# A change to a kernel

A Trainium2 kernel in Tile. Each change is traced through the code before it is run; then its result is given, and at the end why.

## The inputs

From the reference program:

~~~python
D_MODEL = 1024
BATCH = 1
SEQ = 1024
DEPTH = 2
CHUNK = 64
Q_BLOCK = 128
N_MIXERS = 2
N_A = (DEPTH + 1) // 2
N_B = DEPTH // 2
MLA_HEADS = 8
MLA_NOPE = 128
MLA_ROPE = 64
MLA_V = 128
MLA_Q_RANK = 384
MLA_KV_RANK = 256
MLA_IN = MLA_Q_RANK + MLA_KV_RANK + MLA_ROPE
ROPE_THETA = 10000.0
DIFF_HEADS = 8
DIFF_HEAD_DIM = 64
DIFF_V = 2 * DIFF_HEAD_DIM
DIFF_IN = 3 * DIFF_HEADS * 2 * DIFF_HEAD_DIM
D_FF = -(-8 * D_MODEL // (3 * 256)) * 256
ALPHA = (2 * DEPTH) ** 0.25
BETA = (8 * DEPTH) ** -0.25
LN_EPS = 1e-5
RMS_EPS = 1e-6
NEG_BIG = -1e30
kernel_name = "hybrid_mla_diffattn_deepnorm_encoder"
_drawn_inputs = setup_inputs
def setup_inputs(seed: int = 0) -> dict:
    key = jax.random.key(seed)
    ks = jax.random.split(key, 24)
    n = jax.random.normal
    f = jnp.float32
    d = D_MODEL
    return {
        "x": n(ks[0], (BATCH, SEQ, d), f),
        "mla_w_in": n(ks[1], (N_A, d, MLA_IN), f) * d ** -0.5,
        "mla_g_q": 1.0 + 0.02 * n(ks[2], (N_A, MLA_Q_RANK), f),
        "mla_g_kv": 1.0 + 0.02 * n(ks[3], (N_A, MLA_KV_RANK), f),
        "mla_w_uq": n(ks[4], (N_A, MLA_Q_RANK, MLA_HEADS * (MLA_NOPE + MLA_ROPE)), f) * MLA_Q_RANK ** -0.5,
        "mla_w_ukv": n(ks[5], (N_A, MLA_KV_RANK, MLA_HEADS * (MLA_NOPE + MLA_V)), f) * MLA_KV_RANK ** -0.5,
        "mla_w_o": n(ks[6], (N_A, MLA_HEADS * MLA_V, d), f) * (MLA_HEADS * MLA_V) ** -0.5 * BETA,
        "diff_w_in": n(ks[7], (N_B, d, DIFF_IN), f) * d ** -0.5,
        "diff_lam_q1": 0.1 * n(ks[8], (N_B, DIFF_HEAD_DIM), f),
        "diff_lam_k1": 0.1 * n(ks[9], (N_B, DIFF_HEAD_DIM), f),
        "diff_lam_q2": 0.1 * n(ks[10], (N_B, DIFF_HEAD_DIM), f),
        "diff_lam_k2": 0.1 * n(ks[11], (N_B, DIFF_HEAD_DIM), f),
        "diff_g_sub": 1.0 + 0.02 * n(ks[12], (N_B, DIFF_V), f),
        "diff_w_o": n(ks[13], (N_B, DIFF_HEADS * DIFF_V, d), f) * (DIFF_HEADS * DIFF_V) ** -0.5 * BETA,
        "ln_mix_g": 1.0 + 0.02 * n(ks[14], (DEPTH, d), f),
        "ln_mix_b": 0.02 * n(ks[15], (DEPTH, d), f),
        "ffn_w_gu": n(ks[16], (DEPTH, d, 2 * D_FF), f) * d ** -0.5,
        "ffn_w_down": n(ks[17], (DEPTH, D_FF, d), f) * D_FF ** -0.5 * BETA,
        "ln_ffn_g": 1.0 + 0.02 * n(ks[18], (DEPTH, d), f),
        "ln_ffn_b": 0.02 * n(ks[19], (DEPTH, d), f),
    }
def setup_inputs(seed=0):
    import zlib
    import numpy as np
    out = dict(_drawn_inputs(seed))
    spreads = {}
    factors = {'mla_g_q': 8.0, 'mla_g_kv': 8.0, 'diff_lam_k1': 8.0, 'diff_lam_q2': 8.0, 'diff_g_sub': 8.0}
    for name, (base, spread) in spreads.items():
        noise = np.random.default_rng([zlib.crc32(name.encode()), seed]).standard_normal(out[name].shape)
        drawn = base * np.exp(spread * noise) if base else spread * noise
        out[name] = __import__('jax').numpy.asarray(drawn.astype(out[name].dtype))
    for name, factor in factors.items():
        out[name] = (out[name] * factor).astype(out[name].dtype)
    return out
~~~

## The kernel

This version passes the check below. Parts that the changes do not touch are left out, as marked.

~~~python
import itertools
import math
from contextlib import ExitStack
import concourse.bass as bass
import concourse.tile as tile
from concourse import mybir
from concourse._compat import with_exitstack
F32 = mybir.dt.float32
F32R = mybir.dt.float32r
AF = mybir.ActivationFunctionType
ALU = mybir.AluOpType
PSUM = bass.MemoryType.PSUM
DRAM = bass.MemoryType.DRAM
P = 128
S = 1024
D = 1024
NTB = S // P
KD = D // P
H = 8
# ... lines 20 to 26 left out
ALPHA = 4.0 ** 0.25
# ... lines 28 to 35 left out
LAST_ORDER = (6, 7, 4, 5, 2, 3, 0, 1)
# ... lines 37 to 69 left out
):
    nc = tc.nc
    V, A, G, T = nc.vector, nc.scalar, nc.gpsimd, nc.tensor
# ... lines 73 to 79 left out
    wp = ctx.enter_context(tc.tile_pool(name="wp", bufs=3))
    big = ctx.enter_context(tc.tile_pool(name="big", bufs=5))
    ps, ps_bufs, ps_stack = None, None, None
    def banks(name, bufs):
# ... lines 84 to 87 left out
        ps = ps_stack.enter_context(tc.tile_pool(name=name, bufs=1, space=PSUM, reuse_waits="tile"))
    banks("ps0", PS_BUFS_A)
    dr = ctx.enter_context(tc.tile_pool(name="dr", bufs=1, space=DRAM))
# ... lines 91 to 94 left out
    def f32(t):
        return t.bitcast(F32)
    def big_tile(name, dt=F32R):
        return big.tile([P, 2, 1024], dt, tag="big", name=name)
    def ps_s(name):
        return ps.tile([P, 512], F32, tag="s", bufs=ps_bufs[0], name=name)
    def ps_m(name):
        return ps.tile([P, 512], F32, tag="m", bufs=ps_bufs[1], name=name)
    def ps_t(name):
# ... lines 104 to 106 left out
    def small(name, n=1):
        return sp.tile([P, 2], F32, tag="small", name=name, bufs=22)[:, :n]
    def load_w(src, cols, name, hi=None, lo=None, eng=None, raw=None, ins=False):
        if raw is None:
            raw = wp.tile([P, 1024], F32, tag="wr", bufs=2, name=f"r_{name}")
        nc.sync.dma_start(raw[:, :cols], src)
        if hi is None:
            hi = wp.tile([P, 1024], F32R, tag="wh", name=f"h_{name}")
            lo = wp.tile([P, 1024], F32R, tag="wl", name=f"l_{name}")
# ... lines 116 to 136 left out
    def layer_norm(z, sums, junk, y, g, b, name, dst, n=1):
        nmu = small(f"nmu_{name}", 2)
        V.tensor_scalar(nmu[:, 0:1], sums[:, 0:1], sums[:, 1:2], -1.0 / (32 * D), ALU.add, ALU.mult)
        V.tensor_scalar(nmu[:, 1:2], sums[:, 0:1], sums[:, 1:2], -1.0 / D, ALU.add, ALU.mult)
        ssq = small(f"ssq_{name}", 2)
        squares = [
            A.activation(
                junk[i], z[:, i * 512:(i + 1) * 512], AF.Square,
                bias=nmu[:, 0:1], scale=1.0 / 32, accum_out=ssq[:, i:i + 1],
            )
            for i in range(2)
        ]
        centred = V.scalar_tensor_tensor(y, z, nmu[:, 1:2], g, ALU.add, ALU.mult)
        ve = small(f"ve_{name}")
        V.tensor_scalar(ve, ssq[:, 0:1], ssq[:, 1:2], LN_EPS, ALU.add, ALU.add)
        rs = small(f"rs_{name}")
        scaled = G.tensor_tensor(rs, ve, mhalf[:, 0:1], ALU.pow)
        for i in range(n):
            c = slice(i * D // n, (i + 1) * D // n)
            V.scalar_tensor_tensor(y[:, c], y[:, c], rs, b[:, c], ALU.mult, ALU.add)
            nc.sync.dma_start(dst[:, c], y[:, c])
        return squares[0].ins, centred.ins, scaled.ins
# ... lines 159 to 176 left out
    def softmax_block(lp, q_pass, s_bias, i, scale, name, sm=None):
# ... lines 178 to 191 left out
        whole = sm is None
# ... lines 193 to 200 left out
    def transpose_block(ptp, pts, l, i, name):
        qc = (i % 2) * P
        for jq in range(i // 4 + 1):
# ... lines 204 to 208 left out
            for jp in range(2 * jq, 2 * jq + (nj + 1) // 2):
# ... lines 210 to 212 left out
                        ptp.tile([P, 2, 256], F32R, tag=f"pt{c}", name=f"pt{c}_{name}_{jp}") for c in "hl"
                    )
                src = pt[:, (jp % 2) * 256:(jp % 2) * 256 + n * P].rearrange("p (j q) -> p j q", j=n)
# ... lines 216 to 218 left out
    def pv_group(pts, g, v_of, name):
        po = ps_o(f"o_{name}")
        nj = 2 * g + 2
        for j in range(nj):
# ... lines 223 to 225 left out
            first, last = j == 0, j == nj - 1
# ... lines 227 to 246 left out
    def out_proj(side, w_o, o_dram, x_src, x_dst, lng, lnb, xo):
        with tc.tile_pool(name="op0", bufs=2, side=side, reuse_waits="tile") as pool:
            g = bcast_row(pool, lng, D, "mg0", "g")
            b = bcast_row(pool, lnb, D, "mb0", "b")
            wo = []
            for h in range(H):
# ... lines 253 to 262 left out
                raw = wp.tile([P, 1024], F32, tag="wr", bufs=2, name=f"r_wo0_{h}")
                nc.sync.dma_start(raw, w_o[h])
                wo.append(dst)
                if h == H - 2:
                    behind(A.copy(dst[0], raw).ins, ends["exp"])
                    behind(G.tensor_tensor(dst[1], raw, f32(dst[0]), ALU.subtract).ins, ends["norm"])
            prev = None
            for tb in LAST_ORDER:
                nm = f"a0_{tb}"
                of = pool.tile([P, H, P], F32, tag="of", name=f"of_{nm}", bufs=2)
                src = o_dram[tb // 2][:, :, (tb % 2) * P:(tb % 2) * P + P]
                nc.sync.dma_start(of, src.rearrange("h p q -> p h q"))
                ot = pool.tile([P, 2, D], F32R, tag="oh", name=f"oh_{nm}").rearrange("p a (h q) -> p a h q", h=H)
                oh, ol = ot[:, 0], ot[:, 1]
                first = tb == LAST_ORDER[0]
                for hs in (slice(0, 4), slice(4, 8)) if first else (slice(0, 8),):
                    i = A.copy(oh[:, hs], of[:, hs]).ins
                    j = V.tensor_tensor(ol[:, hs], of[:, hs], f32(oh[:, hs]), ALU.subtract).ins
                    if first:
                        behind(i, ends["pth"])
                        behind(j, ends["ptl"])
                if first:
                    behind(A.copy(wo[-1][0], raw).ins, i)
                    behind(V.tensor_tensor(wo[-1][1], raw, f32(wo[-1][0]), ALU.subtract).ins, j)
                zy = pool.tile([P, 2, D], F32, tag="zy", name=f"zy_{nm}")
                z, y = zy[:, 0], zy[:, 1]
                nc.sync.dma_start(z, x_src[tb * P:(tb + 1) * P, :])
                sums = small(f"sum_{nm}", 2)
                junk = []
                for nh in range(2):
                    c = slice(nh * 512, nh * 512 + 512)
                    m = (ps_m if nh == 0 else ps_t)(f"zp_{nm}_{nh}")
                    junk.append(m)
                    mm3(m, [(oh[:, h, :], ol[:, h, :], wo[h][0][:, c], wo[h][1][:, c]) for h in range(H)])
                    V.scalar_tensor_tensor(
                        z[:, c], z[:, c], ALPHA, m, ALU.mult, ALU.add, accum_out=sums[:, nh:nh + 1]
                    )
                if tb == LAST_ORDER[-1]:
                    y = big_tile(f"y_{nm}", F32)[:, 0]
                layer_norm(z, sums, junk, y, g, b, nm, x_dst[tb * P:(tb + 1) * P, :])
                if prev is not None:
                    raw_x(prev[1], xo, prev[0], f"a0_{prev[0]}")
# ... lines 305 to 407 stand in the diff
        c = slice((tb % 4) * P, (tb % 4) * P + P)
        pvs = []
        for kh in range(2):
            pt = ps_s(f"xTp_{name}_{kh}")
            for k in range(4):
                tr(pt[:, k * P:(k + 1) * P], y[:, (4 * kh + k) * P:(4 * kh + k + 1) * P])
            pv = pt.rearrange("p (k t) -> p k t", k=4)
            pvs.append(pv)
            if tb >= 4:
                hi, lo = (t[:, :, c] for t in xo[kh, 0])
                A.copy(hi, pv)
                V.tensor_tensor(lo, pv, f32(hi), ALU.subtract)
                A.copy(xo["r", kh, 0][:, :, c], pv)
        if tb < 4:
            b11, b12, b21, b22 = (xo["r", k, t][:, :, c] for k in range(2) for t in range(2))
            V.tensor_tensor(b12, pvs[0], b11, ALU.subtract)
            A.copy(b22, pvs[1])
            V.tensor_tensor(b11, b22, pvs[0], ALU.subtract)
            V.tensor_tensor(b21, b21, pvs[1], ALU.subtract)
            V.tensor_tensor(b21, b21, b12, ALU.add)
    def new_x(pools, name):
        xo = {}
        for kh in range(2):
            xo[kh, 0] = [
                pools[0].tile([P, 4, 512], F32R, tag=f"x{p}{kh}", name=f"x{p}{kh}_{name}", bufs=1) for p in "hl"
            ]
        for tag, pool, keys in (("ra", pools[1], ((1, 0), (1, 1))), ("rb", pools[2], ((0, 0), (0, 1)))):
            for kh, th in keys:
                xo["r", kh, th] = pool.tile([P, 4, 512], F32, tag=tag, name=f"xr{kh}{th}_{name}", bufs=2)
        return xo
    def split(dst, src, eng):
        hi, lo = dst
        A.copy(hi, src)
        return eng.tensor_tensor(lo, src, f32(hi), ALU.subtract).ins
    turns = {"op": 0}
    def op_unit(src, eng, name, tags=("wh", "wl"), pool=None):
        tag = tags[turns["op"] % len(tags)]
        turns["op"] += 1
        where = wp if tag in ("wh", "wl") else pool
        t = where.tile([P, 2, 512], F32R, tag=tag, name=f"op_{name}", bufs=6 if pool is where else 3)
        turns["last"] = split((t[:, 0], t[:, 1]), src, eng)
        return t
    def swap(side):
        return "left" if side == "right" else "right"
    def ffn(side, xo, xst, pending, layer, x_src, x_dst, lng, lnb, next_x, spare=()):
        nm = f"f{layer}"
        h_dr = [dr.tile([7, P, 4, 512], F32, name=f"h_dr{layer}_{g}") for g in range(3)]
        xst[2].close()
        st = ExitStack()
        pool = st.enter_context(tc.tile_pool(name=f"ff{layer}", bufs=1, side=side, reuse_waits="tile"))
        pool4 = st.enter_context(tc.tile_pool(name=f"ft{layer}", bufs=1, side=swap(side), reuse_waits="tile"))
# ... lines 459 to 466 left out
        def product(o, w, x, first):
            for k in range(4):
                kc = slice(k * P, (k + 1) * P)
                for a, b in ((0, 0), (0, 1), (1, 0)):
                    T.matmul(
                        o, w[:, a, kc], x[b][:, k, :], start=(first and k == 0 and (a, b) == (0, 0)),
                        stop=(k == 3 and a == 1), skip_group_check=True,
                    )
        def load(n):
            if n in r or n >= NFF:
                return
            r[n] = big_tile(f"gr{layer}_{n}", F32).rearrange("p a (b c) -> p (a b) c", b=2)
            nc.sync.dma_start(r[n], w_gu[layer, order[n]])
# ... lines 480 to 482 left out
            t = wp.tile([P, 2, 512], F32, tag="wr", name=f"gp{layer}_{n}", bufs=2)
# ... lines 484 to 487 left out
        def prepare(n, pr):
# ... lines 489 to 493 left out
            a11, a12, a21, a22 = (r[n][:, i] for i in range(4))
# ... lines 495 to 500 left out
            s3 = None
            if pr == "7":
                s3 = wp.tile([P, 2, 512], F32, tag="wr", name=f"s3_{layer}_{n}", bufs=2)[:, 0]
                V.tensor_tensor(s3, a22, a11, ALU.subtract)
            src, eng = {
# ... lines 506 to 508 left out
            eng = V if n < 2 else eng
            ops[n, pr] = op_unit(src, eng, f"g{layer}_{n}_{pr}")
        def consume(n, pr):
            w, nm_ = ops.pop((n, pr)), f"{layer}_{n}"
            if pr in "12":
# ... lines 514 to 518 left out
                p1, g0 = p1g0(n)
# ... lines 520 to 538 left out
            p1, g0 = p1g0(n)
# ... lines 540 to 546 left out
                    V.tensor_tensor(u3, u3, acc[n, "cs"][0], ALU.add)
# ... lines 548 to 585 left out
        load(0)
        load(1)
# ... lines 588 to 590 left out
        r11, r12, r21, r22 = (xo["r", k, t] for k, t in ((0, 0), (0, 1), (1, 0), (1, 1)))
        xs = {}
        for key, where in (("t2", pool), ("t1", pool), ("b22", pool), ("t3", pool), ("t4", pool4)):
            xs[key] = [
                where.tile([P, 4, 512], F32R, tag=f"{key}{p}", name=f"{key}{p}_{nm}") for p in "hl"
            ]
        def part(key, k, src, eng):
            split([t[:, k] for t in xs[key]], src[:, k], eng)
# ... lines 599 to 604 left out
        load_pre(4, V)
        for k in range(4):
            part("b22", k, r22, V)
        load_pre(5, V)
        gates(4)
        load(2)
        for u in stream[:2]:
            prepare(*u)
        for k in range(4):
            V.tensor_tensor(r22[:, k], r22[:, k], r12[:, k], ALU.subtract)
            part("t2", k, r22, V)
        for u in stream[2:ahead]:
            prepare(*u)
        for k in range(4):
            part("t3", k, r11, V)
        for k in range(4):
            part("t4", k, r21, V)
        for i, u in enumerate(stream):
# ... lines 623 to 630 stand in the diff
        st = ExitStack()
        pool = st.enter_context(tc.tile_pool(name=f"fd{layer}", bufs=1, side=side, reuse_waits="tile"))
        stx = ExitStack()
        poolh = stx.enter_context(tc.tile_pool(name=f"fh{layer}", bufs=2, side=swap(side), reuse_waits="tile"))
        poolx = stx.enter_context(tc.tile_pool(name=f"fx{layer}", bufs=1, side=swap(side), reuse_waits="tile"))
        z, sums = {}, {}
        lo_half, hi_half = slice(0, 512), slice(512, 1024)
        groups = ((0, 4), (4, 8), (8, 11))
        tags = ("wh", "o", "wl", "o")
        tt = {
            j: poolx.tile([P, 2, 512], F32, tag=f"tt{j}", name=f"tt{layer}_{j}")
            for j in (range(11) if swap(side) == "left" else reversed(range(11)))
        }
        chain, in_order, banks_read = [], [], []
        def load_down(dst, src):
            i = nc.sync.dma_start(dst, src).ins
            if in_order:
                behind(i, chain[-1])
            chain.append(i)
        def from_h(s, name, tags=tags, late=False):
            for gi, (j0, j1) in enumerate(groups):
                r = poolh.tile([P, 4, 512], F32, tag="rawh", name=f"rh{layer}_{name}_{gi}")
                load_down(r[:, :j1 - j0], h_dr[gi][s, :, :j1 - j0, :])
                for j in range(j0, j1):
                    t = op_unit(r[:, j - j0], V, f"h{layer}_{name}_{j}", tags, pool)
                    if late and j > 1:
                        behind(turns["last"], banks_read[-1])
                    yield t
        def w_block(kh, cs, name):
            for gi, (j0, j1) in enumerate(groups):
                r = big_tile(f"rw{layer}_{name}_{gi}", F32).rearrange("p a (b c) -> p (a b) c", b=2)
                src = w_dn[layer, 11 * kh + j0:11 * kh + j1, :, cs].rearrange("f p c -> p f c")
                load_down(r[:, :j1 - j0], src)
                for j in range(j0, j1):
                    yield r[:, j - j0]
        def unit(src, name, eng=G, tags=tags):
            return op_unit(src, eng, f"w{layer}_{name}", tags, pool)
# ... lines 668 to 697 left out
        def step(o, h, w, tb, first, last):
            c = slice(tb * P, (tb + 1) * P)
            for a, b_ in ((0, 0), (0, 1), (1, 0)):
                T.matmul(
                    o, h[:, a, c], w[:, b_], start=(first and (a, b_) == (0, 0)), stop=(last and a == 1),
                    skip_group_check=True,
                )
        def whole(o, hs, ws, first):
# ... lines 706 to 708 left out
        def rows(half, tb):
            return tb + 4 - 4 * half
        def added(half, cs, o, tb, acc=None, scale=1.0):
            n = rows(half, tb)
            banks_read.append(V.scalar_tensor_tensor(
                z[n][:, cs], z[n][:, cs], scale, o, ALU.mult, ALU.add,
                **({} if acc is None else {"accum_out": sums[n][:, acc:acc + 1]}),
            ).ins)
        def finish(tb, junk, y=None):
            y = z[tb] if y is None else y
            return layer_norm(z[tb], sums[tb], junk, y, g, b, f"{nm}_{tb}", x_dst[tb * P:(tb + 1) * P, :],
                              2 if next_x is None and tb == 3 else 1)
# ... lines 721 to 724 left out
        early = 3
        for tb in range(4):
            z[tb] = pool.tile([P, D], F32, tag="zd", name=f"z{layer}_{tb}", bufs=4)
        hs, ws = from_h(0, "1"), b11()
        with tc.high_priority(100):
            hs, ws = (itertools.chain([next(x) for _ in range(early)], x) for x in (hs, ws))
        x4, y4 = accumulators("x", "x"), accumulators("y", "y")
        whole(x4, hs, ws, True)
        for tb in range(4, 8):
# ... lines 734 to 737 left out
        hs = from_h(3, "5")
        hs = itertools.chain([next(hs)], hs)
        for tb in (4, 5, 6, 7, 0, 1, 2, 3):
# ... lines 741 to 765 left out
        def last(t):
            added(1, lo_half, y4[t], t, 0)
            finish(t, [y4[t], y4[t]])
        new, rest, normed = None, [], []
        if next_x is None:
            hs, ws = [], []
            for h, w in zip(from_h(2, "4", late=True), t4()):
                hs.append(h)
                ws.append(w)
                for t in range(2):
                    step(y4[t], h, w, t, False, len(hs) == 11)
            stx.close()
            last(0)
            last(1)
            for t in range(2, 4):
                for j in range(11):
                    step(y4[t], hs[j], ws[j], t, False, j == 10)
                last(t)
        else:
            gb = big_tile(f"gb_{nm}", F32)
            for i, src in enumerate((lng, lnb)):
                nc.gpsimd.dma_start(gb[:, i], src.partition_broadcast(P))
            whole(y4, from_h(2, "4", ("o",)), t4(), False)
            stx.close()
            new = next_x()
            with tc.high_priority(60):
                for t in range(4, 8):
                    to_xT(z[t], new, t, f"{nm}_{t}", (ps_s, ps_s))
            yb = [big_tile(f"y_{nm}_{i}", F32) for i in range(2)]
            junk = wp.tile([P, 2, 512], F32, tag="wr", name=f"junk_{nm}", bufs=2)
            for t in range(4):
                y = yb[t // 2][:, t % 2]
                V.scalar_tensor_tensor(
                    y[:, lo_half], z[t][:, lo_half], 1.0, y4[t], ALU.mult, ALU.add, accum_out=sums[t][:, 0:1]
                )
                A.copy(y[:, hi_half], z[t][:, hi_half])
            for t in range(4):
                y = yb[t // 2][:, t % 2]
                normed.append(layer_norm(
                    y, sums[t], [junk[:, 0], junk[:, 1]], y, gb[:, 0], gb[:, 1], f"{nm}_{t}",
                    x_dst[t * P:(t + 1) * P, :],
                ))
                rest.append(lambda t=t, y=y: to_xT(y, new, t, f"{nm}_{t}", (ps_t, ps_s)))
# ... lines 809 to 815 stand in the diff
    krp = ast.enter_context(tc.tile_pool(name="krp", bufs=1))
    lat2 = [big_tile("ck_hi"), krp.tile([P, 2, S], F32R, tag="cklo", name="ck_lo")]
    kr1, kr2 = lat2[0][:, 1], lat2[1][:, 1]
    def lat(p, k, t0, n):
        if k < 4:
            return lat4[p][t0 // 512][:, k, t0 % 512:t0 % 512 + n]
        return lat2[p][:, 0, t0:t0 + n]
    early = ast.enter_context(tc.tile_pool(name="a1e", bufs=1))
    ba, cos, sin = (early.tile([P, S], F32, tag=n, name=n) for n in ("ba", "cos", "sin"))
    with tc.tile_pool(name="a0", bufs=2, side="right") as pool:
        xs, win = {}, []
        def load_x(tb, k0=0, k1=KD):
            if tb not in xs:
                xs[tb] = [
                    pool.tile([P, D], dt, tag=tag, name=f"{tag}_{tb}", bufs=2 if tag == "x" else 3)
                    for dt, tag in ((F32, "x"), (F32R, "xh"), (F32R, "xl"))
                ]
            c = slice(k0 * P, k1 * P)
            xt, xh, xl = (t[:, c] for t in xs[tb])
            nc.sync.dma_start(xt, xt_in[tb, :, c])
            A.copy(xh, xt)
            V.tensor_tensor(xl, xt, f32(xh), ALU.subtract)
        def load_w_in(k, n=1):
            hi = pool.tile([P, 704], F32R, tag=f"wih{k}", name=f"wih{k}", bufs=1)
            lo = pool.tile([P, 704], F32R, tag=f"wil{k}", name=f"wil{k}", bufs=1)
            raw = pool.tile([P, 704], F32, tag="wraw", name=f"wraw{k}", bufs=5)
            win.append((hi, lo))
            if n == 1:
                _, j = load_w(w_in_a[k], 704, f"win{k}", hi, lo, G if k > 2 and k % 2 else V, raw, True)
                return j
            for c in (slice(0, 384), slice(384, 704)):
                nc.sync.dma_start(raw[:, c], w_in_a[k][:, c])
                A.copy(hi[:, c], raw[:, c])
                V.tensor_tensor(lo[:, c], raw[:, c], f32(hi[:, c]), ALU.subtract)
# ... lines 850 to 860 left out
        with tc.issue_after(third):
            kt = pool.tile([P, NTB, P], F32, tag="kt", name="kt", bufs=1)
# ... lines 863 to 865 left out
        def project(tbs):
            ms = [(ps_m(f"hq{tb}"), ps_t(f"hk{tb}")) for tb in tbs]
            for k in range(KD):
                kc = slice(k * P, (k + 1) * P)
                wh, wl = win[k]
# ... lines 871 to 878 left out
        def latents(tb, hq, hk):
            junk = pool.tile([P, 384], F32, tag="junk", name=f"junk{tb}")
# ... lines 881 to 899 left out
        def turn_c(tb, cn):
            hf, c, tcs = tb // 4, slice((tb % 4) * P, (tb % 4) * P + P), slice(tb * P, tb * P + P)
            for k0, nk, dst in ((0, 4, [t[hf][:, :, c] for t in lat4]), (4, 2, [t[:, :, tcs] for t in lat2])):
# ... lines 903 to 905 left out
                src = pc[:, :nk * P].rearrange("p (k t) -> p k t", k=nk)
# ... lines 907 to 917 left out
        for tb, cn in done:
            turn_c(tb, cn)
    gs, nlam = cst[:, 16:17], cst[:, 24:25]
# ... lines 921 to 924 left out
        t = wp.tile([P, 5, 64], F32, tag="wr", name="lv", bufs=2)
        for i, src in enumerate((lam_q1, lam_k1, lam_q2, lam_k2)):
# ... lines 927 to 934 left out
    with ast as st:
        pool = st.enter_context(tc.tile_pool(name="a1", bufs=2, reuse_waits="tile"))
        vp = st.enter_context(tc.tile_pool(name="a1v", bufs=12, side="right", reuse_waits="tile"))
        lp = st.enter_context(tc.tile_pool(name="a1l", bufs=4, side="right", reuse_waits="tile"))
        ptp = st.enter_context(tc.tile_pool(name="a1p", bufs=5, side="right", reuse_waits="tile"))
        for t, src in ((cos, c_cos), (sin, c_sin), (ba, c_bias_a)):
            nc.sync.dma_start(t, src)
        vt, qr, qn, kn, wts, lt, pts = {}, {}, {}, {}, {}, {}, {}
        def q_rope(pr, hf):
            if hf == 0:
                wts["p", pr] = load_w(w_a2[pr], 896, f"wa2_{pr}")
            wh, wl = wts["p", pr]
            t0 = hf * 512
            hs = slice(t0, t0 + 512)
# ... lines 949 to 965 left out
        def values(pr, tb):
            wh, wl = wts["p", pr]
# ... lines 968 to 978 left out
        def q_nope(h, hf):
            if hf == 0:
                wts["h", h] = load_w(w_a1[h], 640, f"wa1_{h}")
            wh, wl = wts["h", h]
# ... lines 983 to 991 left out
        def k_nope(h, hf):
            wh, wl = wts["h", h]
# ... lines 994 to 997 left out
            hs = slice(t0, t0 + 512)
# ... lines 999 to 1003 left out
        def score_a(h, i):
            hf, c = i // 4, slice((i % 4) * P, (i % 4) * P + P)
# ... lines 1006 to 1012 left out
            ends["norm"] = G.tensor_scalar(l[:, :n], l[:, :n], r, 1.0, ALU.mult, ALU.mult).ins
            lt[h, i] = l
        def turn_a(h, i):
            transpose_block(ptp, pts.setdefault((h, i // 2), {}), lt.pop((h, i)), i, f"a{h}_{i}")
        def mix_a(h, g):
            hc = slice((h % 2) * P, (h % 2) * P + P)
            po = pv_group(pts.pop((h, g)), g, lambda j: tuple(v[:, hc] for v in vt[h // 2, j]), f"a{h}_{g}")
            ob = vp.tile([P, 256], F32, tag="ob", name=f"ob{h}_{g}", bufs=2)
            A.copy(ob, po[:, :256])
            nc.sync.dma_start(o_dr[0][g][h], ob)
        fill = {}
        def at(slot, fn, *args):
            fill.setdefault(slot, []).append(lambda: fn(*args))
        for fn, args in ((q_rope, (0, 0)), (q_nope, (0, 0)), (k_nope, (0, 0))):
            at(-1, fn, *args)
        for slot, tbs in ((0, (0, 1)), (2, (2, 3)), (3, (4, 5)), (4, (6, 7))):
            for tb in tbs:
                at(slot, values, 0, tb)
        at(0, q_rope, 0, 1)
        at(0, q_nope, 0, 1)
        at(1, k_nope, 0, 1)
        for h in range(1, H):
            b = 8 * (h - 1)
            if h % 2 == 0:
                at(b + 2, q_rope, h // 2, 0)
                for slot, tb in ((3, 0), (4, 1), (6, 2), (7, 3), (8, 4), (8, 5), (9, 6), (11, 7)):
                    at(b + slot, values, h // 2, tb)
                at(b + 7, q_rope, h // 2, 1)
            at(b + 1, q_nope, h, 0)
# ... lines 1042 to 1047 stand in the diff
    def x_pools(name, side):
        stacks = [ExitStack() for _ in range(3)]
        pools = [
            x.enter_context(tc.tile_pool(name=f"{n}{name}", bufs=1, side=side, reuse_waits="tile"))
            for x, n in zip(stacks, ("xo", "xa", "xb"))
        ]
        return new_x(pools, name), stacks + [pools[1]]
    xst, wts = ExitStack(), {}
    def next_x():
        pool = xst.enter_context(tc.tile_pool(name="xp0", bufs=1, side="right", reuse_waits="tile"))
        wts["v", 0] = [load_w(w_b_v[0, kh], 1024, f"wbv0_{kh}") for kh in range(2)]
# ... lines 1059 to 1072 stand in the diff
        lp = st.enter_context(tc.tile_pool(name="b1l", bufs=5, reuse_waits="tile"))
        pool = st.enter_context(tc.tile_pool(name="b1", bufs=2, reuse_waits="tile"))
        ptp = st.enter_context(tc.tile_pool(name="b1p", bufs=4, reuse_waits="tile"))
        bb = pool.tile([P, S], F32, tag="bb", name="bb", bufs=1)
        nc.sync.dma_start(bb, c_bias_b)
        vt, lt, pts, sqs, q_slot = {}, {}, {}, {}, {}
        qt = [big_tile(f"bq{j}") for j in range(2)]
        kt = [big_tile(f"bk{j}") for j in range(2)]
        ob = big_tile("bo", F32)
        q_hi = [qt[0][:, 0], qt[0][:, 1], qt[1][:, 0]]
        q_lo = [qt[1][:, 1]] + [pool.tile([P, S], F32R, tag=f"ql{j}", name=f"ql{j}", bufs=1) for j in range(2)]
        for ql in q_lo:
            for mp in range(2):
                b = slice(64 - mp * 64, 128 - mp * 64)
                z = bb[b, :512]
                i = G.tensor_tensor(ql[b, mp * 512:mp * 512 + 512], z, z, ALU.subtract).ins
                behind(i, normed[-1][2])
        def values_b(pr, tb):
# ... lines 1091 to 1093 left out
            hf, c = tb // 4, slice((tb % 4) * P, (tb % 4) * P + P)
            m = ps_m(f"bv{pr}_{tb}")
# ... lines 1096 to 1103 left out
            i = A.copy(vh, m[:, :256])
            j = V.tensor_tensor(vl, m[:, :256], f32(vh), ALU.subtract)
            vt[pr, tb] = (vh, vl)
            return i.ins, j.ins
        def proj_b(h, which, hf):
            if (which, h) not in wts:
                wts[which, h] = load_w(w_b_qk[h, which], 1024, f"wb{h}_{which}")
            wh, wl = wts[which, h]
            hs = slice(hf * 512, hf * 512 + 512)
# ... lines 1113 to 1160 left out
        def last_rows(tb):
# ... lines 1162 to 1168 left out
        def norm_b2(h, g0=0, g1=4):
            parts = []
# ... lines 1171 to 1179 left out
            if h < H - 2:
                for g in range(g0, g1):
                    nc.sync.dma_start(o_dr[1][g][h], o_rows(h, g))
        fill = {}
        def at(slot, fn, *args):
            fill.setdefault(slot, []).append(lambda: fn(*args))
        def table():
            tc.keep_in_program_order(A.add_instruction(mybir.InstLoadActFuncSet(
                name=nc.get_next_instruction_name(), act_func_set_id=6, engine=mybir.EngineType.Activation)))
        def first_values():
            for tb in range(4, 8):
                out_of_banks = values_b(0, tb)
                if tb < 7:
                    for i, j in zip(normed[tb - 3], out_of_banks):
                        behind(i, j)
        at(-1, first_values)
        at(-1, rest[0])
        at(-1, proj_b, 0, 0, 1)
        for tb in range(4):
            for fn in rest[tb + 1:tb + 2]:
                at(-1, fn)
            at(-1, values_b, 0, tb)
        at(-1, proj_b, 0, 0, 0)
        at(-1, proj_b, 0, 1, 0)
        at(-1, proj_b, 0, 1, 1)
        at(-1, table)
        for h in range(1, H):
            b = 8 * (h - 1)
            for j, slot in enumerate((2, 3, 5, 6) if h < H - 1 else (1, 2, 3, 5)):
                at(b + slot, proj_b, h, j // 2, j % 2 if h < H - 1 else 1 - j % 2)
            if h % 2 == 0:
                for slot, tb in ((1, 0), (3, 1), (6, 2), (7, 3), (8, 4), (9, 5), (10, 6), (13, 7)):
                    at(b + slot, values_b, h // 2, tb)
        for h in range(H - 1):
            at(8 * h + 9, norm_b, h)
            at(8 * h + 10, norm_b2, h)
        at(8 * H - 6, norm_b, H - 1, 3, 4)
# ... lines 1217 to 1234 stand in the diff
    xo, stacks = x_pools("m1", "left")
    pending = proj[0].rest(ln_mix_g[1], ln_mix_b[1], xo)
    banks("ps4", PS_BUFS)
    ffn("right", xo, stacks, pending, 1, xs_dr[2], out, ln_ffn_g[1], ln_ffn_b[1], None)
    ps_stack.close()
def kernel(**inputs):
    import numpy as np
    import concourse.bacc as bacc
    from concourse.bass_utils import run_bass_kernel_spmd
    a = {k: np.asarray(v) for k, v in inputs.items()}
    f = np.float32
    def cc(v):
        return np.ascontiguousarray(v)
    w_uq = a["mla_w_uq"][0].reshape(NQ, P, H, 192)
    w_ukv = a["mla_w_ukv"][0].reshape(NKV, P, H, 256)
    w_a1 = np.concatenate(
        [
            w_uq[..., :128].transpose(2, 1, 0, 3).reshape(H, P, NQ * P),
# ... lines 1253 to 1269 left out
    c_cos = np.concatenate([cos.T] * 4, axis=0)
    c_sin = np.concatenate([sin.T, -sin.T] * 2, axis=0)
# ... lines 1272 to 1308 left out
    dram, args = {}, []
    for name, v in arrays.items():
        v = cc(v)
        dram[f"in_{name}"] = v
        args.append(nc.dram_tensor(f"in_{name}", v.shape, mybir.dt.from_np(v.dtype), kind="ExternalInput").ap())
    args.append(nc.dram_tensor("out_0_dram", (S, D), F32, kind="ExternalOutput").ap())
# ... lines 1315 to 1318 left out
~~~

## The check

Each version is built for the chip and then run in the instruction-level simulator with its race detector on. The run must end, and the outputs must be finite and agree with the reference within bounds. A version can fail by a data race, a semaphore race, a deadlock, NaN or inf, wrong values, a read of memory that it has not written, or a refusal by the build. The simulator fills memory that was never written with NaN and refuses most reads of bytes that still belong to an earlier tile. Tile gives a tile its slot at its first write; tiles of one tag take their slots in the order in which the code first writes them, while other ready work may be reordered; a deadlock over slots is found when the kernel is built.

## Change 1, to the kernel above

~~~diff
--- before.py
+++ after.py
@@ -305,103 +305,149 @@
                 prev = (tb, y)
         return lambda: raw_x(prev[1], xo, prev[0], f"a0_{prev[0]}")
     class OutProj:
-        HEADS = H - 2
-        def __init__(self, side, w_dr, o_dram, o_here, x_src, x_dst, scale):
+        ROWS = (2, 3, 0, 1)
+        def __init__(self, side, w_dr, o_dram, raws, more, whole, here, x_src, x_dst):
             self.st = ExitStack()
-            self.pool = self.st.enter_context(tc.tile_pool(name="op1", bufs=2, side=side, reuse_waits="tile"))
-            self.o_dram, self.o_here, self.x_src, self.x_dst, self.scale = o_dram, o_here, x_src, x_dst, scale
-            self.oh, self.z, self.sums, self.m = {}, {}, {}, {}
-            for tb in LAST_ORDER[:2]:
-                self.of(tb)
-            self.wo = []
-            for h in range(H):
-                if h < self.HEADS:
-                    t = self.pool.tile([P, 2, D], F32, tag=f"wo{h}", name=f"wo1_{h}", bufs=1)
-                    nc.sync.dma_start(t, w_dr[h])
-                    t = t.bitcast(F32R)
-                    self.wo.append((t[:, 0], t[:, 1]))
-                else:
-                    t = [wp.tile([P, D], F32, tag=f"w{p}", name=f"w{p}o1_{h}") for p in "hl"]
-                    for p in range(2):
-                        nc.sync.dma_start(t[p], w_dr[h][:, p])
-                    self.wo.append([x.bitcast(F32R) for x in t])
-        def of(self, tb):
-            nm, n = f"a1_{tb}", self.HEADS
-            k = LAST_ORDER.index(tb)
-            first = k < 2
-            of = (wp if k < 4 else self.pool).tile(
-                [P, H, P], F32, tag="wr" if k < 4 else f"z{LAST_ORDER[k % 2]}", name=f"of_{nm}", bufs=2 if k < 4 else 1,
-            )[:, :n]
-            src = self.o_dram[tb // 2][:n, :, (tb % 2) * P:(tb % 2) * P + P]
-            nc.sync.dma_start(of, src.rearrange("h p q -> p h q"))
-            if tb == LAST_ORDER[0]:
-                hl = [wp.tile([P, D], F32R, tag=f"w{p}", name=f"o{p}_{nm}") for p in "hl"]
+            self.pool = self.st.enter_context(tc.tile_pool(name="op1", bufs=1, side=side, reuse_waits="tile"))
+            self.w_dr, self.o_dram, self.raws, self.x_src, self.x_dst = w_dr, o_dram, raws, x_src, x_dst
+            self.whole, self.here, self.more = whole, here, more
+            self.w, self.a, self.z, self.sums, self.junk, self.turn = {}, {}, {}, {}, {}, 0
+            self.p1, self.p17 = [
+                [t[:, i] for t in (wp.tile([P, 2, 512], F32, tag=f"w{j}", name=f"p{n}{j}_o1") for j in "hl")
+                 for i in range(2)]
+                for n in ("1", "17")
+            ]
+        def ring(self, name):
+            return self.pool.tile([P, 2, 512], F32R, tag="op", name=f"oo{name}", bufs=16)
+        def weights(self, p):
+            for k in range(4):
+                t = self.w[p, k] = self.ring(f"w{p}_{k}")
+                nc.sync.dma_start(f32(t), self.w_dr[p][k])
+        def load(self, t, h):
+            for g in range(4):
+                nc.sync.dma_start(t[:, g * 256:(g + 1) * 256], self.o_dram[g][h])
+            return t
+        def raw(self, h):
+            self.turn += 1
+            t = self.load(self.raws[self.turn % 2], h)
+            return t[:, :512], t[:, 512:]
+        def upper(self, k):
+            t = self.whole[k] if k < 2 else self.here[:, k % 2]
+            return t[:, :512], t[:, 512:]
+        def operand(self, p, k, src, eng):
+            t = self.a[p, k] = self.ring(f"a{p}_{k}")
+            split((t[:, 0], t[:, 1]), src, eng)
+        def scratch(self, name):
+            t = wp.tile([P, 2, 512], F32, tag="wr", name=f"s{name}", bufs=2)
+            return t[:, 0], t[:, 1]
+        def low_heads(self):
+            self.weights("1")
+            for k in range(4):
+                a11, a21 = self.raw(k)
+                self.operand("1", k, a11, V)
+                s3, _ = self.scratch(f"o3_{k}")
+                G.tensor_tensor(s3, a11, a21, ALU.subtract)
+                self.operand("7", k, s3, G)
+            self.weights("7")
+        def high_rows(self, k):
+            a11, a21 = self.raw(k)
+            s2, s1 = self.scratch(f"o1_{k}")
+            G.tensor_tensor(s1, a21, self.upper(k)[1], ALU.add)
+            G.tensor_tensor(s2, s1, a11, ALU.subtract)
+            self.operand("6", k, s2, V)
+            self.operand("5", k, s1, V)
+        def low_rows(self, k):
+            a11, a21 = self.raw(k)
+            a12, a22 = self.upper(k)
+            s4, s1 = self.scratch(f"o4_{k}")
+            G.tensor_tensor(s1, a21, a22, ALU.add)
+            G.tensor_tensor(s1, a11, s1, ALU.subtract)
+            G.tensor_tensor(s4, s1, a12, ALU.add)
+            self.operand("3", k, s4, V)
+        def product(self, p, i, bank):
+            m = bank(f"zp_a1_{p}_{i}")
+            for k in range(4):
+                a, w = self.a[p, k], self.w[p, k]
+                for x, y in ((0, 0), (0, 1), (1, 0)):
+                    T.matmul(m, a[:, x, i * P:(i + 1) * P], w[:, y], start=(k == 0 and x == y), stop=(k == 3 and x == 1))
+            return m
+        def first(self, i):
+            A.copy(self.p1[i], self.product("1", i, ps_m))
+        def seventh(self, i):
+            V.tensor_tensor(self.p17[i], self.p1[i], self.product("7", i, ps_m), ALU.add)
+        def rows(self, tb, z):
+            self.z[tb], self.sums[tb] = z, small(f"sum_a1_{tb}", 2)
+            nc.sync.dma_start(z, self.x_src[tb * P:(tb + 1) * P, :])
+        def based(self, tb):
+            z, p = self.z[tb], (self.p1 if tb < 4 else self.p17)[tb % 4]
+            A.activation(z, z, AF.Copy, scale=ALPHA)
+            for nh in range(2):
+                c = slice(nh * 512, nh * 512 + 512)
+                G.tensor_tensor(z[:, c], z[:, c], p, ALU.add)
+        def added(self, tb, nh, m, last=False):
+            z, c = self.z[tb], slice(nh * 512, nh * 512 + 512)
+            if last:
+                V.scalar_tensor_tensor(
+                    z[:, c], z[:, c], 1.0, m, ALU.mult, ALU.add, accum_out=self.sums[tb][:, nh:nh + 1]
+                )
             else:
-                if first:
-                    t = self.pool.tile([P, 2, D], F32R, tag="oh", name=f"oh_{nm}", bufs=1)
-                else:
-                    t = big_tile(f"oh_{nm}")
-                hl = [t[:, p] for p in range(2)]
-            self.oh[tb] = [t.rearrange("p (h q) -> p h q", h=H) for t in hl]
-            if first:
-                self.z[tb] = self.pool.tile([P, D], F32, tag=f"z{tb}", name=f"z_{nm}", bufs=1)
-            elif k % 2 == 0:
-                self.pair = big_tile(f"z_{nm}", F32)
-            if not first:
-                self.z[tb] = self.pair[:, k % 2]
-            nc.sync.dma_start(self.z[tb], self.x_src[tb * P:(tb + 1) * P, :])
-            self.sums[tb] = small(f"sum_{nm}", 2)
-            self.split(tb, slice(0, n), of)
-        def split(self, tb, hs, o):
-            oh, ol = (t[:, hs] for t in self.oh[tb])
-            A.activation(oh, o, AF.Copy, scale=self.scale)
-            V.scalar_tensor_tensor(ol, o, self.scale, f32(oh), ALU.mult, ALU.subtract)
-        def product(self, tb, nh, heads, stop):
-            if (tb, nh) not in self.m:
-                where = ps_t if (nh and tb not in LAST_ORDER[:2]) or (tb, heads[0]) == (LAST_ORDER[1], self.HEADS) else ps_m
-                self.m[tb, nh] = where(f"zp_a1_{tb}_{nh}_{heads[0]}")
-            m, c = self.m[tb, nh], slice(nh * 512, nh * 512 + 512)
-            oh, ol = self.oh[tb]
-            start = heads[0] in (0, self.HEADS) and not (heads[0] and tb not in LAST_ORDER[:2])
-            for h in heads:
-                for a, w in ((oh, 0), (oh, 1), (ol, 0)):
-                    T.matmul(
-                        m, a[:, h, :], self.wo[h][w][:, c], start=(start and h == heads[0] and a is oh and w == 0),
-                        stop=(stop and h == heads[-1] and a is ol), skip_group_check=True,
-                    )
-        def added(self, tb, nh, scale, last):
-            z, c = self.z[tb], slice(nh * 512, nh * 512 + 512)
-            kw = {"accum_out": self.sums[tb][:, nh:nh + 1]} if last else {}
-            V.scalar_tensor_tensor(z[:, c], z[:, c], scale, self.m[tb, nh], ALU.mult, ALU.add, **kw)
-        def early(self, tb, heads):
-            for nh in range(2):
-                self.product(tb, nh, heads, heads[-1] == self.HEADS - 1)
-            if heads[-1] == self.HEADS - 1:
+                V.tensor_tensor(z[:, c], z[:, c], m, ALU.add)
+        def low_z(self):
+            for i, j in zip(self.ROWS, "hl"):
+                self.rows(i, wp.tile([P, D], F32, tag=f"w{j}", name=f"z_a1_{i}"))
+        def rest(self, lng, lnb, xo):
+            self.raws = self.raws[1:] + self.more
+            t = big_tile(f"z_a1_l", F32)
+            for i in range(2):
+                self.rows(self.ROWS[2 + i], t[:, i])
+            for i in self.ROWS:
+                self.based(i)
+            gb = [wp.tile([P, D], F32, tag=f"w{j}", name=f"g{j}_a1") for j in "hl"]
+            for t, src in zip(gb, (lng, lnb)):
+                nc.gpsimd.dma_start(t, src.partition_broadcast(P))
+            def finish(tb, m):
+                z = self.z[tb]
+                layer_norm(z, self.sums[tb], [m, m], z, *gb, f"a1_{tb}", self.x_dst[tb * P:(tb + 1) * P, :])
+            for j in range(2):
+                t = big_tile(f"z_a1_{j}", F32)
+                for i in range(2):
+                    self.rows(4 + self.ROWS[2 * j + i], t[:, i])
+            for i in self.ROWS:
+                self.based(4 + i)
+            for i in self.ROWS:
+                m = self.product("6", i, ps_m)
+                self.added(i, 1, m)
                 for nh in range(2):
-                    self.added(tb, nh, ALPHA, False)
-                    del self.m[tb, nh]
-        def late(self, tb):
-            self.split(tb, slice(self.HEADS, H), self.o_here(tb))
-            first = tb in LAST_ORDER[:2]
-            for nh in range(2):
-                self.product(tb, nh, range(self.HEADS if first else 0, H), True)
-                self.added(tb, nh, 1.0 if first else ALPHA, True)
-        def rest(self, lng, lnb, xo):
-            gb = big_tile("gb1", F32)
-            for i, src in enumerate((lng, lnb)):
-                nc.gpsimd.dma_start(gb[:, i], src.partition_broadcast(P))
+                    self.added(4 + i, nh, m)
+            self.weights("4")
+            for k in range(4):
+                self.operand("4", k, self.upper(k)[1], V)
+            for i in self.ROWS:
+                m = self.product("5", i, ps_t)
+                self.added(i, 1, m)
+                self.added(4 + i, 1, m, True)
+            self.weights("2")
+            for k in range(4):
+                self.operand("2", k, self.upper(k)[0], V)
+            for i in self.ROWS:
+                m = self.product("4", i, ps_m)
+                self.added(4 + i, 0, m, True)
+                finish(4 + i, m)
+            self.weights("3")
+            for k in range(4):
+                self.low_rows(k)
             prev = None
-            for tb in LAST_ORDER:
-                if tb not in LAST_ORDER[:2]:
-                    self.of(tb)
-                if tb != LAST_ORDER[0]:
-                    self.late(tb)
-                z = self.z[tb]
-                layer_norm(z, self.sums[tb], [self.m[tb, nh] for nh in range(2)], z, gb[:, 0], gb[:, 1],
-                           f"a1_{tb}", self.x_dst[tb * P:(tb + 1) * P, :])
+            for i in self.ROWS:
+                m = self.product("2", i, ps_t)
+                self.added(i, 0, m, True)
+                raw_x(self.z[4 + i], xo, 4 + i, f"a1_{4 + i}")
+            for i in self.ROWS:
+                m = self.product("3", i, ps_m)
+                self.added(i, 1, m, True)
+                finish(i, m)
                 if prev is not None:
                     raw_x(self.z[prev], xo, prev, f"a1_{prev}")
-                prev = tb
+                prev = i
             self.st.close()
             return lambda: raw_x(self.z[prev], xo, prev, f"a1_{prev}")
     def raw_x(y, xo, tb, name):
@@ -623,8 +669,8 @@
             if i + ahead < len(stream):
                 prepare(*stream[i + ahead])
             consume(*u)
-            if i % 5 == 0 and 40 <= i < 40 + 5 * len(spare):
-                spare[i // 5 - 8]()
+            if i % 3 == 0 and 39 <= i < 39 + 3 * len(spare):
+                spare[i // 3 - 13]()
         st.close()
         for i in (1, 0):
             xst[i].close()
@@ -809,7 +855,8 @@
         st.close()
         return new, rest, normed
     o_dr = [[dr.tile([H, P, 256], F32, name=f"o_dr{l}_{g}") for g in range(4)] for l in range(2)]
-    wo_dr = [dr.tile([P, 2, D], F32, name=f"wo_dr{h}") for h in range(H)]
+    wo_dr = {p: dr.tile([4, P, 2, 512], F32, name=f"wo_dr{p}") for p in "1763542"}
+    wt_dr = [dr.tile([P, 4, 512], F32, name=f"wt_dr{k}") for k in range(4)]
     xs_dr = [dr.tile([S, D], F32, name=f"xs_dr{l}") for l in range(3)]
     lat4 = [[big_tile(f"c{p}{hf}").rearrange("p a (b t) -> p (a b) t", b=2) for hf in range(2)] for p in range(2)]
     ast = ExitStack()
@@ -1042,6 +1089,27 @@
             at(b + 2, k_nope, h, 0)
             at(b + (6 if h < H - 1 else 4), q_nope, h, 1)
             at(b + (7 if h < H - 1 else 5), k_nope, h, 1)
+        parts, raw_t = [(k, q) for k in range(4) for q in range(4)], {}
+        def take(i):
+            k, q = parts[i]
+            raw_t[i] = pool.tile([P, 4, P], F32, tag="ws", name=f"ws{i}", bufs=3)
+            for j in range(2):
+                src = w_o_b[k + 4 * j].rearrange("p (b c) -> p b c", b=2)[:, :, q * P:(q + 1) * P]
+                nc.sync.dma_start(raw_t[i][:, 2 * j:2 * j + 2], src)
+        def combine(i):
+            t = raw_t[i]
+            tc.keep_in_program_order(G.tensor_tensor(t[:, 0], t[:, 1], t[:, 0], ALU.subtract))
+            G.tensor_tensor(t[:, 1], t[:, 3], t[:, 1], ALU.subtract)
+            G.tensor_tensor(t[:, 3], t[:, 3], t[:, 0], ALU.subtract)
+            G.tensor_tensor(t[:, 2], t[:, 2], t[:, 3], ALU.subtract)
+        def put(i):
+            k, q = parts[i]
+            nc.sync.dma_start(wt_dr[k][:, :, q * P:(q + 1) * P], raw_t.pop(i))
+        for i in range(len(parts)):
+            slot = 16 + 2 * i
+            at(slot, take, i)
+            at(slot + 1, combine, i)
+            at(slot + 2, put, i)
         at(12, constants)
         attention(score_a, turn_a, mix_a, fill, 2, (0, 0))
     banks("ps2", PS_BUFS)
@@ -1059,14 +1127,23 @@
         return new_xT(pool, "f0")
     xo, stacks = x_pools("m0", "right")
     pending = out_proj("left", w_o_a, o_dr[0], x, xs_dr[0], ln_mix_g[0], ln_mix_b[0], xo)
-    def split_wo(h, c):
-        cs = slice(c * 512, c * 512 + 512)
-        raw = wp.tile([P, 1024], F32, tag="wr", name=f"pwo{h}_{c}", bufs=2)[:, :512]
-        nc.sync.dma_start(raw, w_o_b[h][:, cs])
-        nc.sync.dma_start(wo_dr[h][:, :, cs], f32(op_unit(raw, V, f"pwo{h}_{c}")))
+    def split_wo(p, k):
+        raw = wp.tile([P, 2, 512], F32, tag="wr", name=f"pwo{p}_{k}", bufs=2)[:, 0]
+        if p in "123"[:2]:
+            src = w_o_b[k + 4 * "12".index(p)][:, :512]
+        elif p == "3":
+            src = w_o_b[k + 4][:, 512:]
+        else:
+            src = wt_dr[k][:, "5746".index(p)]
+        nc.sync.dma_start(raw, src)
+        t = wp.tile([P, 2, 512], F32R, tag=("wh", "wl")[turns["op"] % 2], name=f"op_pwo{p}_{k}")
+        turns["op"] += 1
+        A.activation(t[:, 0], raw, AF.Copy, scale=gs)
+        V.scalar_tensor_tensor(t[:, 1], raw, gs, f32(t[:, 0]), ALU.mult, ALU.subtract)
+        nc.sync.dma_start(wo_dr[p][k], f32(t))
     xT, rest, normed = ffn(
         "left", xo, stacks, pending, 0, xs_dr[0], xs_dr[1], ln_ffn_g[0], ln_ffn_b[0], next_x,
-        [lambda h=h, c=c: split_wo(h, c) for h in range(H) for c in range(2)],
+        [lambda p=p, k=k: split_wo(p, k) for p in "1763542" for k in range(4)],
     )
     banks("ps3", PS_BUFS_B)
     with ExitStack() as st:
@@ -1217,18 +1294,31 @@
         at(8 * H - 5, norm_b2, H - 1, 3, 4)
         at(8 * H - 4, norm_b, H - 1, 2, 3)
         at(8 * H - 3, norm_b2, H - 1, 2, 3)
-        first, second = LAST_ORDER[:2]
         proj = []
         def begin_out():
             xst.close()
-            proj.append(OutProj("right", wo_dr, o_dr[1], last_rows, xs_dr[1], xs_dr[2], gs))
+            whole = [f32(kt[0][:, i]) for i in range(2)]
+            proj.append(OutProj(
+                "right", wo_dr, o_dr[1], [f32(q_hi[1]), f32(q_lo[1])], [f32(q_lo[2])], whole, ob, xs_dr[1], xs_dr[2],
+            ))
+            proj[0].low_heads()
+        def out_part(name, *a):
+            return lambda: getattr(proj[0], name)(*a)
+        def whole_heads():
+            for i in range(2):
+                proj[0].load(proj[0].whole[i], 4 + i)
         b = 8 * (H - 1) - 2
         at(b, begin_out)
-        for slot, what, args in (
-            (3, "early", (first, (0, 1))), (4, "early", (first, (2, 3))), (5, "early", (first, (4, 5))),
-            (8, "early", (second, tuple(range(H - 2)))), (9, "late", (first,)),
-        ):
-            at(b + slot, lambda what, *a: getattr(proj[0], what)(*a), what, *args)
+        at(b + 2, whole_heads)
+        at(b + 3, lambda: proj[0].low_z())
+        for j, i in enumerate(OutProj.ROWS):
+            at(b + 3 + j // 2, out_part("first", i))
+            at(b + 5 + j // 2, out_part("seventh", i))
+        at(b + 6, out_part("weights", "6"))
+        for k in range(3):
+            at(b + 6 + k // 2, out_part("high_rows", k))
+        at(b + 7, out_part("high_rows", 3))
+        at(b + 7, out_part("weights", "5"))
         attention(score_b, turn_b, mix_b, fill, 2, (0, 60))
         norm_b(H - 1, 0, 2)
         norm_b2(H - 1, 0, 2)
~~~

### Trace

1. The hunks in order.
 - `OutProj` is rewritten as a seven-product scheme: ring tag `op` (16 slots of 4 KiB), `p1`/`p17` in `wh`/`wl`, scratch in `wr`, `z` in `wp` and `big`, banks from `ps_m`/`ps_t`.
 - `spare` now runs every third unit, starting at 39.
 - `wo_dr` becomes seven DRAM tiles, and four `wt_dr` tiles are added.
 - Attention A gains `take`/`combine`/`put` with tag `ws`.
 - `split_wo` scales by `gs` and has 28 calls.
 - The tail of attention B schedules the products from slot 54.

2. Weight algebra. Before `combine`, `t[:,0..3]` holds B11, B12, B21, B22 (`w_o_b[k + 4 * j]`, halves `b`). The four lines give t0=B12−B11=T1, t1=B22−B12=T3, t3=B22−T1=T2 and t2=B21−T2=−T4. `"5746".index(p)` maps 5→T1, 7→T3, 4→−T4, 6→T2. Products 1, 2 and 3 take B11, B21 and B22. `gs` is per partition, which is the contracted row, so scaling weights in place of activations is linear and equal.

3. Activation algebra. Operand 7 is A11−A21; 5 is A21+A22; 6 is that minus A11; 3 is A11−(A21+A22)+A12; 4 is A22; 2 is A12. In `rest`, C11=P1+P2, C12=P1+P6+P5+P3, C21=P1+P7+P6+P4' (P4' already negative) and C22=P1+P7+P6+P5. The loops add exactly these. Each half has one `last=True` addition, and it is the final one: (4+i,1) on P5, (4+i,0) on P4, (i,0) on P2, (i,1) on P3. Both `sums` columns are therefore written.

4. Spare count. `39 <= i < 39 + 84`, so the first trip i=39 gives index 0, i=81 gives 14, and i=120 gives 27. Is the stream longer than 120? Its construction is left out. The old last call was at i=115, and 22 blocks of seven products are 154 units; even with two products removed for each of six early blocks, 142 remain. This is likely fine but not printed. With a spare every third unit, the `wh`/`wl` tile six allocations back is an earlier unit or an earlier spare, neither of which needs a later unit, so preparation only loses lead. The placement of `gp` tiles in `wr` is left out.

5. Slots 16 to 48 in attention A. Part i is taken at 16+2i, combined one slot later and stored at 16+2i+2; the last trip is 46/47/48. Tiles `[P,4,128]` match `wt_dr[k][:, :, q*P:(q+1)*P]`. GpSimd touches only SBUF here. The tag adds 3×2 KiB to pool `a1`, and the total cannot be formed from what is printed. `keep_in_program_order` now receives a `G.tensor_tensor` result, where the older call passes `A.add_instruction(...)`; the builder's types are not printed.

6. Op ring. `low_heads` first-writes w1(4), a1/a7(8), w7(4): 16. `first` frees 8; w6 and four of the a6/a5 tiles take those, and `seventh` frees 8 for the remaining four plus w5. In `rest`, P6 frees 8 for w4+a4, P5 frees 8 for w2+a2, P4 frees 8 for w3+a3. Each wait points to products that need only older tiles. The pool is 16×4=64 KiB; the old one was six `wo` of 8, `oh` 8 and two z of 4, also 64. No growth and no cycle.

7. Is `q_hi[1]`/`q_lo[1]` free at slot 54? The zero blocks at `mp * 512` show that one q buffer holds one 512-query half of a head. Three buffers in rotation number head 6 as 12, 13 and head 7 as 14, 15, hence buffers 0, 1, then 2, 0. Buffer 1 is head 6's upper half. With the lookahead argument 2, its scores (slots 52 to 55) are issued at 50 to 53. The assignment line is left out, but this rotation agrees with projections at 49 and 50. `kt[0]` (head 6 if indexed by parity) is refilled at 56, after the last head 6 score. Heads 4 and 5 were stored by slot 50.

8. `high_rows(3)` at 61 reads head 7's upper rows. `norm_b2(7,3,4)` is at 59 and `norm_b2(7,2,3)` at 8·8−3=61, registered earlier in the same list. Head 6 finished at 58. Lower rows are read only in `rest`, after `norm_b2(H - 1, 0, 2)`. Closed, taking `ob` as indexed by head parity.

9. A sharper suspicion: `rest` runs after the `with ExitStack() as st` body, so pool `b1` is closed, yet `low_rows` writes and reads `q_lo[1]` and `q_lo[2]`. The `m1` pools open on the left over that space. Who writes there first? Pools reserve an area, but the slot comes at first write; the first `xo` write is `raw_x(self.z[4 + i]...)`, placed after all `low_rows`. The same shape appears in `ffn`: `xst[2].close()` precedes the reads of `r11` and `r12`, and `t4` in a later pool is written after them. The release depends on all accessors, so `xo` waits for the last read of `q_lo`, and `low_rows` needs nothing of `xo`. Neither an overwritten operand nor a cycle follows.

10. `big` has five slots. `kt[0]` and `ob` are held through `low_rows`; qt0, qt1 and kt1 become free for the three z pairs. `raws[1:]` drops `q_hi[1]`, so qt0 can be released. `wh` and `wl` hold p1, p17 and one z each, three of three; `gb` waits for p1, whose last readers, `based` for rows 0 to 3, come before it.

11. `small`: the four `sums` of rows 4 to 7 hold slots while finishes 4 to 7 take sixteen more. Slots come from a free pool and each finish releases its four; 4 plus a few is below 22.

12. Engines and PSUM. `based` uses GpSimd on `p1`/`p17`, both SBUF. `seventh` and `added` give VectorE one PSUM input, within the Trainium skill's limit of one. Each product has a whole bank; `start` is true only for k=0 and (0,0), so the skill's rule on `first_mm` clearing a bank × quadrant harms no second group. The ends of P1 and P7 are copied out before reuse.

13. Transposed input order: all `raw_x(4+i)` precede `raw_x(i)`, which `b12 = pvs[0] - b11` needs. The pending row 1 lies in `big`, so closing `op1` leaves it intact. The loop variables `n` and `j` in `p1, p17` are visible to the nested generator, and `*gb` fills `g, b`.

14. Nothing printed breaks. The riskiest new access is `q_lo` after its pool closes, closed by `raw_x(self.z[4 + i], xo, ...)` coming after `low_rows`. Remaining doubt lies in the 6 KiB of `ws` and the unseen `wr` order. The forecast is a pass.

Verdict before the run: it passes the check (chance of passing: 75 in 100).

### Result

The version passed the check.

## Why change 1 passed

A near version deadlocked:

~~~text
DeadlockException: Deadlock detected!
Tile zp_a1_1_0_15518 (needed by I-15519, InstMatmult from kernel.py::372) is waiting for a slot of tag 'm' of pool 'ps3' (bufs=2); all of that tag's slots are held by zp_a1_1_2_15414, zp_a1_1_3_15428.
Tile ooa1_2_15197 (needed by I-15198, InstTensorCopy from kernel.py::482) is waiting for a slot of tag 'op' of pool 'op1' (bufs=12); all of that tag's slots are held by ooa1_0_15173, ooa1_1_15185, ooa7_0_15178, ooa7_1_15190, oow1_0_15153, oow1_1_15155, oow1_2_15157, oow1_3_15159, oow7_0_15161, oow7_1_15163, oow7_2_15165, oow7_3_15167.
[cut]
~~~

From that version to this one (the hunks that bear on the fault; 3 others are left out):

~~~diff
--- before.py
+++ after.py
@@ -319,5 +319,5 @@
             ]
         def ring(self, name):
-            return self.pool.tile([P, 2, 512], F32R, tag="op", name=f"oo{name}", bufs=12)
+            return self.pool.tile([P, 2, 512], F32R, tag="op", name=f"oo{name}", bufs=16)
         def weights(self, p):
             for k in range(4):
@@ -343,5 +343,4 @@
         def low_heads(self):
             self.weights("1")
-            self.weights("7")
             for k in range(4):
                 a11, a21 = self.raw(k)
@@ -350,4 +349,5 @@
                 G.tensor_tensor(s3, a11, a21, ALU.subtract)
                 self.operand("7", k, s3, G)
+            self.weights("7")
         def high_rows(self, k):
             a11, a21 = self.raw(k)
@@ -394,7 +394,13 @@
                 V.tensor_tensor(z[:, c], z[:, c], m, ALU.add)
         def low_z(self):
+            for i, j in zip(self.ROWS, "hl"):
+                self.rows(i, wp.tile([P, D], F32, tag=f"w{j}", name=f"z_a1_{i}"))
+        def rest(self, lng, lnb, xo):
+            self.raws = self.raws[1:] + self.more
+            t = big_tile(f"z_a1_l", F32)
+            for i in range(2):
+                self.rows(self.ROWS[2 + i], t[:, i])
             for i in self.ROWS:
-                self.rows(i, self.pool.tile([P, D], F32, tag=f"z{i}", name=f"z_a1_{i}"))
-        def rest(self, lng, lnb, xo):
+                self.based(i)
             gb = [wp.tile([P, D], F32, tag=f"w{j}", name=f"g{j}_a1") for j in "hl"]
             for t, src in zip(gb, (lng, lnb)):
~~~

The easiest place to break was the `op` ring. No slot of product 1 comes free before all four `a1_k` exist, because `product` runs `k` from 0 to 3 over `self.a[p, k]` and `self.w[p, k]`, all four rows read each of these tiles, and with two `m` banks the third row cannot start until an earlier row has finished.

The near version wrote `weights("1")` and `weights("7")` first, 8 tiles. It then wrote `ooa1_0`, `ooa7_0`, `ooa1_1` and `ooa7_1`, 12 in all, which is exactly the message's holder list at `bufs=12`. `ooa1_2` waited at I-15198 for a slot that only a finished product 1 could give back. `zp_a1_1_2` and `zp_a1_1_3`, the first two of `ROWS`, held both `m` banks, so `zp_a1_1_0` waited behind them.

This version's `low_heads` writes 4 + 8 + 4 = 16 tiles, and the ring has `bufs=16`. `self.weights("7")` also follows the operands, so product 1 can complete once `ooa1_3`, the 11th tile, is written; in the near version's order it was the 15th. The order alone would then clear this wait even at 12 slots (not run). The four extra slots, 16 KiB, replace the four 4 KiB `z{i}` tiles, which `low_z` and `rest` now put in `wp` and `big`.

The rule: by the check's text, tiles of one tag take slots in the order in which the code first writes them, and a slot stays held until its tile's last access, read or write.

On a chip. No chip run of this version is shown, and a pass in the simulator leaves that open.

The trace in hindsight. The forecast was right. Step 6 decided it: it counted 4 + 8 + 4 against 16 slots and named which finished product frees each later group; the near version's holder list shows the same ring full at 12, with only four of the eight operands written. Step 14 ranks `q_lo` as the riskiest access, while the run points to the ring.

Step 4 rested on the unseen length of `stream`, step 5 on the unprinted pool space and builder type, step 7 on the left-out q buffer assignment, and step 8 on the indexing of `ob`. The pass settles for this build and simulator the 6 KiB of `ws`, the `keep_in_program_order` argument, the `wr` order and the 22 `small` slots.

To carry over. When a multi-product scheme draws weights and operands from one ring, list the tiles in first-write order up to the last one the first product needs. Where every row of the product reads each of its tiles and there are fewer banks than rows, as here, that count must fit in the ring, because nothing is released earlier.
